# A change to a kernel

A Trainium2 kernel in raw Bass. Each change is traced through the code before it is run; then its result is given, and at the end why.

## The inputs

From the reference program:

~~~python
D_MODEL = 1024
BATCH = 1
SEQ = 512
DEPTH = 2
RET_HEADS = 4
RET_DK = 128
RET_DV = 256
RET_CHUNK = 128
SWA_Q_HEADS = 16
SWA_KV_HEADS = 2
SWA_HEAD_DIM = 64
WINDOW = 128
SWA_BLOCK = 128
D_FF = 2816
ROPE_THETA = 10000.0
NORM_EPS = 1e-6
MAX_POS_OFFSET = 1024
N_MOD = 9
RET_QK_WIDTH = RET_HEADS * RET_DK
RET_V_WIDTH = RET_HEADS * RET_DV
SWA_Q_WIDTH = SWA_Q_HEADS * SWA_HEAD_DIM
SWA_KV_WIDTH = SWA_KV_HEADS * SWA_HEAD_DIM
IN_SPLITS = (RET_QK_WIDTH, RET_QK_WIDTH, RET_V_WIDTH, RET_V_WIDTH, SWA_Q_WIDTH, SWA_KV_WIDTH, SWA_KV_WIDTH, D_MODEL, D_MODEL)
IN_COLS = sum(IN_SPLITS)
kernel_name = 'hybrid_retention_swa_macaron_adaln'
_drawn_inputs = setup_inputs
def setup_inputs(seed: int = 0) -> dict:
    key = jax.random.key(seed)
    ks = jax.random.split(key, 20)
    f32 = jnp.float32
    def dense(k, shape, fan_in, mult=1.0):
        return jax.random.normal(k, shape, f32) * (mult * fan_in ** -0.5)
    def gains(k, shape):
        return 1.0 + 0.05 * jax.random.normal(k, shape, f32)
    x = jax.random.normal(ks[0], (BATCH, SEQ, D_MODEL), f32)
    c = jax.random.normal(ks[1], (BATCH, D_MODEL), f32)
    offset = jax.random.randint(ks[2], (BATCH, 1), 0, MAX_POS_OFFSET, dtype=jnp.int32)
    positions = (offset + jnp.arange(SEQ, dtype=jnp.int32)[None, :]).astype(jnp.int32)
    return {
        'x': x,
        'c': c,
        'positions': positions,
        'norm_ffn1': gains(ks[3], (DEPTH, D_MODEL)),
        'norm_mix': gains(ks[4], (DEPTH, D_MODEL)),
        'norm_ffn2': gains(ks[5], (DEPTH, D_MODEL)),
        'final_norm': gains(ks[6], (D_MODEL,)),
        'w_ada': dense(ks[7], (DEPTH, D_MODEL, N_MOD * D_MODEL), D_MODEL, 0.5),
        'b_ada': 0.02 * jax.random.normal(ks[8], (DEPTH, N_MOD * D_MODEL), f32),
        'ffn1_w_up': dense(ks[9], (DEPTH, D_MODEL, 2 * D_FF), D_MODEL),
        'ffn1_w_down': dense(ks[10], (DEPTH, D_FF, D_MODEL), D_FF),
        'ffn2_w_up': dense(ks[11], (DEPTH, D_MODEL, 2 * D_FF), D_MODEL),
        'ffn2_w_down': dense(ks[12], (DEPTH, D_FF, D_MODEL), D_FF),
        'w_in': dense(ks[13], (DEPTH, D_MODEL, IN_COLS), D_MODEL),
        'sinks': jax.random.normal(ks[14], (DEPTH, SWA_Q_HEADS), f32),
        'w_branch_ret': dense(ks[15], (DEPTH, RET_V_WIDTH, D_MODEL), RET_V_WIDTH),
        'w_branch_swa': dense(ks[16], (DEPTH, SWA_Q_WIDTH, D_MODEL), SWA_Q_WIDTH),
        'w_out': dense(ks[17], (DEPTH, D_MODEL, D_MODEL), D_MODEL),
    }
def setup_inputs(seed=0):
    import zlib
    import numpy as np
    out = dict(_drawn_inputs(seed))
    spreads = {}
    factors = {'norm_ffn1': 5.276, 'norm_mix': 3.673, 'norm_ffn2': 5.129, 'sinks': 38.052}
    for name, (base, spread) in spreads.items():
        noise = np.random.default_rng([zlib.crc32(name.encode()), seed]).standard_normal(out[name].shape)
        drawn = base * np.exp(spread * noise) if base else spread * noise
        out[name] = jnp.asarray(drawn.astype(out[name].dtype))
    for name, factor in factors.items():
        out[name] = (out[name] * factor).astype(out[name].dtype)
    return out
~~~

## The kernel

This version passes the check below. Parts that the changes do not touch are left out, as marked.

~~~python
import numpy as np
import concourse.bass as bass
from concourse import mybir
from contextlib import ExitStack, contextmanager
D, T, DEPTH, P = 1024, 512, 2, 128
FF = 2816
KT = D // P
TT = T // P
FT = FF // P
HALF = FT // 2
RH, DV = 4, 256
QH, HD = 16, 64
EPS = 1e-6
MOD_TILES = 9 * KT
RQ, RK, RG, SQ, SK, SV, GR, GS = 0, 4, 16, 24, 32, 33, 34, 42
RV_COL = 1024
UP_UNIT, DOWN_UNIT = KT * P, HALF * P
HALF_PAIRS = HALF + KT // 2
# ... lines 19 to 22 left out
HEAD0 = V0 + V_PAIRS
GATE_S0 = HEAD0 + 3 * RH
GATE_R0 = GATE_S0 + KT
OUT0 = GATE_R0 + KT
FFN2 = OUT0 + KT // 2
LAYER_PAIRS = FFN2 + FFN_PAIRS
# ... lines 29 to 36 stand in the diff
LAYER_SPLITS = 4 * KT
LAYER_ROPES = 1 + 4 * RH
LAYER_SIDES = 1 + 6 * RH
ADDED = KT - 2
H_IN_A = 2 * KT - HALF
LAYER_SHIFTS = 10
LAYER_USED = 2 + (KT - 1) + 2
LAG, SPREAD_AT = 3, 2
# ... lines 45 to 57 left out
K_ID, K_COL = 0, P
K_FOLD = K_COL + 8
K_DECAY = K_FOLD + P
# ... lines 61 to 84 left out
def decoder(nc, x, c, positions, norm_ffn1, norm_mix, norm_ffn2, final_norm, w_ada, b_ada,
            ffn1_w_up, ffn1_w_down, ffn2_w_up, ffn2_w_down, w_in, sinks, w_branch_ret,
            w_branch_swa, w_out, consts, out):
    F, R, I32 = mybir.dt.float32, mybir.dt.float32r, mybir.dt.int32
    ACT, ALU, AX = mybir.ActivationFunctionType, mybir.AluOpType, mybir.AxisListType
    ctx = ExitStack()
    with ctx:
        def sb(name, shape, dtype):
            return ctx.enter_context(nc.sbuf_tensor("sb_" + name, shape, dtype))
        def sem(name):
            return ctx.enter_context(nc.semaphore(name))
        XV = sb("x_or_values", [P, KT, T], F)
        Hhi, Hlo = sb("h_hi", [P, KT, T], R), sb("h_lo", [P, KT, T], R)
        Ahi, Alo = sb("a_hi", [P, 2 * KT, T], R), sb("a_lo", [P, 2 * KT, T], R)
        raw = [sb(f"raw{s}", [P, DOWN_UNIT], F) for s in range(2)]
        Whi = [sb(f"w_hi{s}", [P, DOWN_UNIT], R) for s in range(2)]
        Wlo = [sb(f"w_lo{s}", [P, DOWN_UNIT], R) for s in range(2)]
        K = sb("consts", [P, K_DECAY + 3 * D], F)
# ... lines 103 to 107 left out
        mod = sb("mod", [P, MOD_TILES], F)
        gain = sb("gain", [P, KT], F)
        half_gate = sb("half_gate", [P, KT], F)
        sink = sb("sinks", [P, DEPTH * QH], F)
        sm = sb("small", [P, 128], F)
        scratch = sb("scratch", [P, 12544], F)
        ret_last = sb("ret_last", [P, 2 * P], F)
        def view(at, n):
            return scratch[:, at:at + n]
        squares = view(0, 1024).rearrange("p (s t) -> p s t", s=2)
        square_sum = view(1024, T)
# ... lines 119 to 125 stand in the diff
        shift_acc = [view(10496 + P * n, P) for n in range(4)]
        rstd_row = view(3584, 512)
        side, work = view(6400, 512), view(6912, 512)
        tbuf = [view(7424 + 512 * s, 512) for s in range(3)]
        xtok = view(0, 4096).rearrange("p (t d) -> p t d", d=D)
        vec_rows = view(6400, 384).rearrange("p (a c) -> p a c", c=P)
        xn = [xtok[:, :, P * k:P * (k + 1)] for k in range(KT)]
# ... lines 133 to 150 left out
        ident, ones = K[:, K_ID:K_ID + P], K[:, K_COL + 4:K_COL + 5]
        fold_rows = K[:, K_FOLD:K_FOLD + P]
        rstd = sm[:, 0:16]
# ... lines 154 to 158 left out
        shift_col = sm[:, 112:116]
        pA = [ctx.enter_context(nc.psum_tensor(f"ps_proj{s}", [P, T], F)) for s in range(2)]
        pM = ctx.enter_context(nc.psum_tensor("ps_mid", [P, 4, T], F))
        pO = ctx.enter_context(nc.psum_tensor("ps_o", [P, T], F))
        pS = ctx.enter_context(nc.psum_tensor("ps_small", [P, T], F))
# ... lines 164 to 171 stand in the diff
        hi_ready, lo_ready = sem("hi_ready"), sem("lo_ready")
        unit_done = sem("unit_done")
        bank_free = [sem("bank_free0"), sem("bank_free1")]
        first_in = [sem(f"first_in{n}") for n in range(2 * KT)]
# ... lines 176 to 181 stand in the diff
        cols_ps, cols_done, c_done = sem("cols_ps"), sem("cols_done"), sem("c_done")
        xt_ps, xt_done = sem("xt_ps"), sem("xt_done")
        pos_in, pos_done, ang_done_r, ang_done_s, tables_done = sem("pos_in"), sem("pos_done"), sem("ang_done_r"), sem("ang_done_s"), sem("tables_done")
        sq_total, sums_done = sem("sq_total"), sem("sums_done")
        sq_ready, sq_used, ss_ready, rstd_ready, rb_ready = sem("sq_ready"), sem("sq_used"), sem("ss_ready"), sem("rstd_ready"), sem("rb_ready")
        gain_ready, gx_hi, gx_lo, h_used = sem("gain_ready"), sem("gx_hi"), sem("gx_lo"), sem("h_used")
        shift_in = [sem("shift_in0"), sem("shift_in1")]
        shift_read, shift_made, shift_ps, shift_cols, scaled = sem("shift_read"), sem("shift_made"), sem("shift_ps"), sem("shift_cols"), sem("scaled")
        row_ready = sem("row_ready")
        key_biased, sv_biased, sv_ps = sem("key_biased"), sem("sv_biased"), sem("sv_ps")
        t_ready, split_hi, split_lo = sem("t_ready"), sem("split_hi"), sem("split_lo")
        act_hi, act_lo = sem("act_hi"), sem("act_lo")
        x_out, x_back = sem("x_out"), sem("x_back")
        v_ps, v_mean, v_done = sem("v_ps"), sem("v_mean"), sem("v_done")
        sv_done, k_zero, k_done = sem("sv_done"), sem("k_zero"), sem("k_done")
        v_hi_done, s_hi_done, s_lo_done = sem("v_hi_done"), sem("s_hi_done"), sem("s_lo_done")
        swapped, rope_done = sem("swapped"), sem("rope_done")
        key_in, head_in, own_copied = sem("key_in"), sem("head_in"), sem("own_copied")
        scores, masked, max_ready, exp_ready, p_ready = sem("scores"), sem("masked"), sem("max_ready"), sem("exp_ready"), sem("p_ready")
        pt_ps, pt_done, o_ps, o_hi, o_done = (sem(n) for n in ("pt_ps", "pt_done", "o_ps", "o_hi", "o_done"))
        st_ps, st_done, y_ps, ysq, ysum, y_free, var_ps, var_done = (sem(n) for n in ("st_ps", "st_done", "y_ps", "ysq", "ysum", "y_free", "var_ps", "var_done"))
        mg_ready, mg_hi, mg_lo = sem("mg_ready"), sem("mg_hi"), sem("mg_lo")
        z_ready, y_first, y_last, o_first, o_last, stored = (sem(n) for n in ("z_ready", "y_first", "y_last", "o_first", "o_last", "stored"))
        carrier = {"sp": sem("sp_carrier"), "pool": sem("pool_carrier"), "dve": sem("dve_carrier")}
        dve_step, act_step, pool_step = sem("dve_step"), sem("act_step"), sem("pool_step")
        up_v = [w.rearrange("l (k p) (g m c) -> l g m p k c", p=P, g=2, c=P) for w in (ffn1_w_up, ffn2_w_up)]
# ... lines 208 to 213 left out
        class Steps:
            def __init__(self, eng, own):
                self.eng, self.sem, self.base, self.n, self.made = eng, own, 0, 0, 0
            def mark(self, ins):
                ins.then_inc(self.sem, 1)
                self.n += 1
                self.made += 1
            def wait(self):
                self.eng.wait_ge(self.sem, self.base + self.n)
# ... lines 223 to 231 left out
        def pair_no(l, off):
            return l * LAYER_PAIRS + off
# ... lines 234 to 251 left out
        def stage_no(l, name):
            return 3 * l + STAGE[name]
        def shift_no(l, name):
            return LAYER_SHIFTS * l + SHIFT_NO[name]
        def normalised(name, k):
# ... lines 257 to 262 stand in the diff
            else:
                if l < DEPTH - 1:
                    work()
        def in_last_layer(eng, l, work):
            if l > DEPTH - 2:
                work()
        block = ctx.enter_context(nc.Block())
        def angles(eng, st, col, n, ang, tmp):
            def op(out, in0, *a):
                st.mark(eng.tensor_scalar(out, in0, *a))
                st.wait()
# ... lines 274 to 276 left out
            for part in (C1, C2, C3):
                op(tmp, n, part, None, ALU.mult)
                st.mark(eng.tensor_tensor(ang, ang, tmp, ALU.subtract))
                st.wait()
            return eng.tensor_scalar(ang, ang, float(np.float32(-3.1415925)), float(np.float32(3.1415925)), ALU.max, ALU.min)
        @block.sync
        def _(sp):
            sp.dma_start(K[:, 0:K_DECAY], consts[:, 0:K_DECAY]).then_inc(const_in, 16)
            sp.dma_start(vec_rows[0:8, 0, :], c.rearrange("b (k p) -> (b k) p", p=P)).then_inc(const_in, 16)
            def load(b, s, src, k=KT, carried=False):
                sp.wait_ge(lo_ready, 2 * b + s + 1)
                if carried:
                    sp.sem_inc(carrier["sp"], 1)
                sp.dma_start(raw[s][:, 0:k * P].rearrange("p (k c) -> p k c", k=src.shape[1]), src).then_inc(landed[s], 16)
            def shift_load(l, name, p, srcs):
                for s in range(2):
                    sp.wait_ge(shift_made, shift_no(l, name) + 2 * p + s - 1)
                    sp.sem_inc(carrier["sp"], 1)
# ... lines 295 to 299 left out
            def ffn_loads(l, f, half):
                name, first = FFN[f]
                b0 = pair_no(l, first + half * HALF_PAIRS)
                def up(i, b, carried=False):
                    for s in range(2):
                        load(b, s, up_v[f][l, s, HALF * half + i], carried=carried)
# ... lines 306 to 313 stand in the diff
                    shift_load(l, "mix", 0, (in_v[l, SK], in_v[l, SV]))
                with sp.Fori(1 if half else 3, HALF) as i:
                    up(i, b0 + i)
                if half and f:
                    next_shift_load(l, 1)
                with sp.Fori(0, KT // 2) as j:
                    for s in range(2):
                        load(b0 + HALF + j, s, down_v[f][l, half, 2 * j + s], HALF)
            def tables():
# ... lines 323 to 343 stand in the diff
                load(pair_no(l, KV_PAIR), 1, in_v[l, SV])
                for j in range(2 * V_PAIRS):
                    if j == 4:
                        sp.wait_ge(sq_ready, 3 * KT * l + 2 * KT)
                        sp.dma_start(x_spill, XV[:, :, :].rearrange("p k t -> p (k t)")).then_inc(x_out, 16)
# ... lines 349 to 362 left out
                sp.sem_inc(carrier["sp"], 1)
# ... lines 364 to 384 left out
        def _(pool):
# ... lines 386 to 471 left out
        def _(act):
# ... lines 473 to 480 left out
            def split_weights(b, s, n):
                act.wait_ge(landed[s], 16 * (b + 1))
                act.wait_ge(unit_done, 2 * b + s + 1)
                act.activation(Whi[s][:, 0:n], raw[s][:, 0:n], ACT.Copy).then_inc(hi_ready, 1)
# ... lines 485 to 498 left out
            def load_job(l, q):
                for s in range(2):
                    act.wait_ge(ada_used, 2 * job_no(l, q) + s + 1)
                    act.dma_start(ada_raw[s], ada_v[l, q, s]).then_inc(ada_in[s], 16)
# ... lines 503 to 525 left out
            def first_pairs(l, f, load):
                name, first = FFN[f]
                b0, g0, a0 = pair_no(l, first), gated_no(l, first), FT * (2 * l + f)
                def gate(p):
                    act.wait_ge(scaled, 4 * l + 2 * f + p + 1)
                    act.wait_ge(bank_free[1], g0 + p + 1)
                    act.activation(side, work, ACT.Silu, bias=shift_col[:, 2 * p:2 * p + 1]).then_inc(bank_free[0], 1)
                def rest(p):
                    act.wait_ge(bank_free[1], g0 + p + 2)
                    act.activation(Ahi[:, p, :], work, ACT.Copy).then_inc(act_hi, 1)
                def hi(*ks):
# ... lines 537 to 551 left out
                split_weights(b0 + 2, 1, UP_UNIT)
                rest(1)
                split_weights(b0 + 3, 0, UP_UNIT)
            def ffn(l, f):
                name, first = FFN[f]
                for half in range(2):
# ... lines 558 to 568 stand in the diff
                            load(l, i)
                        split_weights(b + 1, 1, n_next)
                        act.wait_ge(bank_free[1], g + 2)
                        act.activation(Ahi[:, i, :], work, ACT.Copy).then_inc(act_hi, 1)
                    if half == 0:
                        if f:
                            first_pairs(l, f, lambda: None)
                        else:
# ... lines 577 to 584 stand in the diff
                        with act.Fori(3, HALF - 1) as i:
                            up(i, UP_UNIT, job)
                        up(HALF - 1, DOWN_UNIT, None if f else (lambda l, i: load_job(l, q0 + i - 1)))
                    else:
                        own = None if f else (lambda l, i: load_job(l, q0 + i))
                        up(0, UP_UNIT, (lambda l, i: load_next_layers_job(l, FIRST_JOBS)) if f else own)
# ... lines 591 to 624 left out
            def copy_own(no, w, half):
                blocks = pM[:, 0:2, :].rearrange("p a (n b j) -> p a n b j", n=2, b=2)
                act.wait_ge(scores, no + 1)
                if half:
                    act.activation(weights[w], blocks[:, :, :, 1, :], ACT.Copy).then_inc(own_copied, 1)
                else:
                    act.activation(weights[w][:, :, 1, :], blocks[:, :, 1, 1, :], ACT.Copy).then_inc(own_copied, 1)
# ... lines 632 to 639 left out
            def swa_out(no, tile):
                act.wait_ge(o_ps, no + 1)
                act.activation(Ahi[:, KT + tile, :], pO[:, :], ACT.Copy).then_inc(o_hi, 1)
            def values_hi(l, i):
                act.wait_ge(y_ps, RH * l + i + 1)
                act.activation(v_hi[:, 0:TT - 1], V[:, bass.ds(i, 1), 0:TT - 1, :].rearrange("p h t e -> p (h t) e"), ACT.Copy).then_inc(v_hi_done, 1)
            def decayed_hi(no, part):
                n = RET_SPLIT[part]
                w, at = T - P * n, RET_AT[n][1]
                act.wait_ge(st_done, RET_PARTS * no + part + 1)
                act.activation(s_hi[:, part, 0:w], ret_s[RET_TO[n]][:, at:at + w], ACT.Copy).then_inc(s_hi_done, 1)
            def ret_hi(l, k):
                act.wait_ge(t_ready, LAYER_SPLITS * l + NORM_SPLIT["ret"] + k + 1)
                act.activation(Ahi[:, k, :], tbuf[0], ACT.Copy).then_inc(split_hi, 1)
            act.wait_ge(x_in, 16)
            for t in range(TT):
# ... lines 656 to 675 stand in the diff
                def hi(*ks):
                    for k in ks:
                        norm_hi(l, "mix", k, b)
                split_weights(b + 1, 0, UP_UNIT)
                hi(0)
# ... lines 681 to 687 left out
                act.wait_ge(bank_free[1], gated_no(l, KV_PAIR) + 2)
                act.activation(rk, rk, ACT.Identity, bias=shift_col[:, 1:2]).then_inc(sv_biased, 1)
                def key_swap():
                    act.wait_ge(bank_free[0], gated_no(l, KV_PAIR) + 2)
                    act.activation(rq, rq, ACT.Identity, bias=shift_col[:, 0:1]).then_inc(key_biased, 1)
# ... lines 693 to 804 left out
        def _(dve):
# ... lines 806 to 816 left out
            def split_weights(b, s, n):
                dve.wait_ge(hi_ready, 2 * b + s + 1)
                dve.tensor_tensor(Wlo[s][:, 0:n], raw[s][:, 0:n], Whi[s][:, 0:n].bitcast(F), ALU.subtract).then_inc(lo_ready, 1)
            def ada_sum_job(l, q, slot):
                no = job_no(l, q)
                for k in range(KT):
# ... lines 823 to 827 left out
                    else:
                        ins = dve.scalar_tensor_tensor(ada_acc, ada_raw[s][:, k % 4, :], col, ada_acc, ALU.mult, ALU.add)
# ... lines 830 to 840 left out
            def ada_store(fold, q, n, bias):
                dve.wait_ge(ada_fold, fold + 1)
                for a in range(4):
                    rows = slice(32 * a, 32 * (a + 1))
# ... lines 845 to 888 left out
            def norm_lo(l, name, k):
                hi, lo = normalised(name, k)
# ... lines 891 to 897 left out
            def first_pairs(l, f):
                name, first = FFN[f]
                b0, g0, a0 = pair_no(l, first), gated_no(l, first), FT * (2 * l + f)
# ... lines 901 to 914 left out
                def tile(k):
                    norm_tile(l, name, k)
                def lo(k):
# ... lines 918 to 949 left out
            def add_gated(s, g, b, m):
                dve.wait_ge(unit_done, 2 * b + s + 3)
                dve.scalar_tensor_tensor(XV[:, m, :], pA[s][:, :], half_gate[:, bass.ds(m, 1)], XV[:, m, :],
                                         ALU.mult, ALU.add).then_inc(bank_free[s], 1)
            def halve_gate(l, name):
                at = MOD_COL[name] + 2 * KT
                dve.wait_ge(mod_done, fold_no(l, {"ffn1": GATE_FOLD, "mix": MIX_FOLD, "ffn2": REST_FOLD}[name]) + 2)
                st.mark(dve.tensor_scalar(half_gate[:, :], mod[:, at:at + KT], 0.5, None, ALU.mult))
                st.wait()
                dve.sem_inc(carrier["dve"], 1)
            def ffn(l, f):
                name, first = FFN[f]
                for half in range(2):
# ... lines 963 to 976 stand in the diff
                        if jobs:
                            jobs(i)
                    def own_job(n):
                        n = HALF_JOBS * half + n
                        ada_sum_job(l, FIRST_JOBS + n, n)
# ... lines 982 to 984 left out
                    if half == 0:
                        if f:
                            first_pairs(l, f)
                        else:
                            if l > 0:
                                made = st.made
# ... lines 991 to 998 stand in the diff
                        up(2, UP_UNIT, job, False)
                        with st.loop(3, HALF - 1, 0) as i:
                            up(i, UP_UNIT, job)
                        up(HALF - 1, DOWN_UNIT, None if f else (lambda n: own_job(n - 1)))
                        if f == 0:
# ... lines 1004 to 1050 left out
            def rope(no, side_no, ps, cos, sin, outs, s=None):
                dve.wait_ge(swapped, side_no + 1)
                dve.wait_ge(rope_done, no + 1)
                first = dve.tensor_tensor(work, ps[:, :], cos[:, :], ALU.mult)
# ... lines 1055 to 1063 left out
            def maxima(no, l, i, t, half, w):
# ... lines 1065 to 1083 left out
                st.wait()
                dve.tensor_tensor(two(sink_d[w]), two(neg_m[w]), neg_sink, ALU.subtract).then_inc(max_ready, 1)
            def normalise(no, w):
                dve.wait_ge(exp_ready, no + 1)
                st.mark(dve.tensor_tensor(rden[w], row_sum[w], exp_sink[w], ALU.add))
                st.wait()
                st.mark(dve.reciprocal(rden[w], rden[w]))
                st.wait()
                p = probs[w][:, 0:T].rearrange("p (n k) -> p n k", n=4)
                dve.tensor_tensor(p, p, rden[w].unsqueeze(2).broadcast_to([P, 4, P]), ALU.mult).then_inc(p_ready, 1)
            def probs_out(no, half):
                turned = pM[:, 2, :].rearrange("p (a n i) -> p a n i", a=2, n=2)
# ... lines 1096 to 1103 left out
            def swa_out(no, tile):
                dve.wait_ge(o_hi, no + 1)
                dve.tensor_tensor(Alo[:, KT + tile, :], pO[:, :], Ahi[:, KT + tile, :].bitcast(F), ALU.subtract).then_inc(o_done, 1)
            def first_columns(n, at):
                dve.wait_ge(first_used, KT * (n + 1))
                dve.tensor_copy(first_row[n], row_banks[n]).then_inc(row_copied, 1)
# ... lines 1110 to 1116 stand in the diff
                    dve.wait_ge(xt_ps, k + 1)
# ... lines 1118 to 1143 stand in the diff
                def lo(k):
                    norm_lo(l, "mix", k)
                def scaled_unit(s, to):
                    dve.wait_ge(unit_done, 2 * b + s + 3)
                    dve.tensor_tensor(to, pA[s][:, :], rstd_row, ALU.mult).then_inc(bank_free[s], 1)
# ... lines 1149 to 1336 left out
            dve.wait_ge(rstd_ready, 4 * DEPTH + 1)
            for n in range(TT):
                dve.wait_ge(y_first, n + 1)
                dve.tensor_scalar(out_tok[:, n, 0:T], pM[:, n, :], rstd[:, n:n + 1], None, ALU.mult).then_inc(o_first, 1)
        @block.tensor
        def _(pe):
            pe.sem_inc(unit_done, 2)
            pe.sem_inc(y_ps, 1)
            pe.wait_ge(const_in, 16 * 2)
            pe.transpose(pO[:, 0:KT], vec_rows[0:KT, 0, :], ident[0:KT, 0:KT]).then_inc(c_ps, 1)
            pe.wait_ge(c_done, 1)
            def first_rows(n):
                tile, k, bank = first_raw[n % FIRST_BUFS], n % KT, row_banks[n // KT]
                col = c_act[:, k:k + 1].broadcast_to([P, 32])
                pe.wait_ge(first_in[n], 16)
                for a in range(ROW_GROUPS):
                    last = pe.matmul(bank[32 * a:32 * (a + 1), :], col, tile[:, 256 * a:256 * (a + 1)], start=(k == 0), stop=(k == KT - 1))
                last.then_inc(first_used, 1)
# ... lines 1355 to 1364 stand in the diff
                    pe.wait_ge(xt_done, k - 3)
# ... lines 1366 to 1373 stand in the diff
                last = pe.transpose(pS[:, 64 + MOD_TILES * n:64 + MOD_TILES * (n + 1)], vec_rows[0:MOD_TILES, 1 + n, :],
                                    ident[0:MOD_TILES, 0:MOD_TILES])
            last.then_inc(cols_ps, 1)
            def turn_squares(no):
                pe.wait_ge(sq_total, no + 1)
# ... lines 1379 to 1393 left out
            def product(bank, s, k, hi, lo, first, last):
                w = slice(P * k, P * (k + 1))
                pe.matmul(bank, Whi[s][:, w], hi, start=first, stop=False)
                pe.matmul(bank, Whi[s][:, w], lo, start=False, stop=False)
                return pe.matmul(bank, Wlo[s][:, w], hi, start=False, stop=last)
# ... lines 1399 to 1405 left out
            def unit(b, g, s, tiles, at=0, n=KT, waits={}, used=(), after={}, bank=None, freed=None):
                start_unit(b, g if freed is None else freed, s)
                bank = pA[s][:, :] if bank is None else bank
                for k in range(n):
                    if k in waits:
                        pe.wait_ge(*waits[k])
                    last = product(bank, s, k, *tiles(at + k), k == 0, k == n - 1)
                    if k in used:
                        last.then_inc(h_used, 1)
                    if k in after:
                        after[k]()
                last.then_inc(unit_done, 1)
# ... lines 1418 to 1422 left out
            def first_pair(l, name, b, g, used=(), between=None):
                no = stage_no(l, name)
                def spread():
                    spread_rstd(4 * l + NORM_NO[name], pO, 0).then_inc(rb_ready, 1)
                unit(b, g, 0, h_tile, waits={k: (gx_lo, KT * no + k + 1) for k in range(KT)}, after={4: lambda: turn_squares(no)})
# ... lines 1428 to 1433 left out
            def fold_jobs(fold, end, slot, n):
                pe.wait_ge(ada_part_done, end)
                pe.matmul(pC[:, 0:8 * n], fold_rows, ada_part[:, 8 * slot:8 * (slot + n)], start=True, stop=True).then_inc(ada_fold, 1)
            def spread_rstd(no, bank, at):
                pe.wait_ge(rstd_ready, no + 1)
# ... lines 1439 to 1471 stand in the diff
                    b0, g0 = pair_no(l, first + half * HALF_PAIRS), gated_no(l, first + half * HALF_PAIRS)
                    a0 = FT * (2 * l + f) + HALF * half
                    q0 = FIRST_JOBS + HALF_JOBS * half
                    def tile(k):
                        return normalised(name, k)
                    def deferred_pairs():
                        first_pair(l, name, b0, g0)
                        for s in range(2):
                            unit(b0 + 1, g0 + 1, s, h_tile, used=range(H_IN_A, KT - 1) if s else (), bank=pair_banks[1][s], freed=g0)
# ... lines 1481 to 1508 stand in the diff
                    def down(j, between=lambda: None):
                        for s in range(2):
                            unit(b0 + HALF + j, g0 + HALF + j, s, a_tile, 0, HALF,
                                 {0: (act_lo, a0 + HALF), HALF - 1: (act_lo, a0 + HALF + 1)})
                            if s == 0:
# ... lines 1514 to 1738 left out
~~~

## The check

Each version is built for the chip and then run in the instruction-level simulator with its race detector on. The run must end, and the outputs must be finite and agree with the reference within bounds. A version can fail by a data race, a semaphore race, a deadlock, NaN or inf, wrong values, a read of memory that it has not written, or a refusal by the build. The simulator fills memory that was never written with NaN and refuses most reads of bytes that still belong to an earlier tile.

## Change 1, to the kernel above

~~~diff
--- before.py
+++ after.py
@@ -29,8 +29,7 @@
 UNGATED = V_PAIRS
 LAYER_GATED = LAYER_PAIRS - UNGATED
 JOBS, FIRST_JOBS = 36, 8
-FIRST_BUFS, FIRST_AHEAD, ROWS_BETWEEN = 9, 3, (3, 6)
-ROW_GROUPS = 4
+FIRST_BUFS, ROW_GROUPS, XN_DVE = 9, 4, 4
 HALF_JOBS = (JOBS - FIRST_JOBS) // 2
 GATE_JOBS, MIX_JOBS = HALF - 2, HALF + 4
 FOLDS = 4
@@ -119,7 +118,7 @@
         merged_ret = view(0, 4096).rearrange("p (k t) -> p k t", t=T)
         ada_raw = [view(at, 1024).rearrange("p (k c) -> p k c", c=256) for at in (4096, 5120)]
         ada_acc = view(6144, 256)
-        first_row = [view(7424 + 256 * n, 256) for n in range(2)]
+        first_row, early_row = [view(7424 + 256 * n, 256) for n in range(2)], view(7936, 256)
         ada_turned = view(8960, 256)
         ada_part = view(9216, 8 * 28)
         shift_raw = [view(at, UP_UNIT) for at in (9472, 11008)]
@@ -164,8 +163,10 @@
         last_banks = [pA[0], pA[1], pO, pS]
         pC, pU = pM[:, 3, :], pM[:, 2, :]
         row_banks, turn_banks = [pM[:, 2, 0:256], pM[:, 1, 0:256]], [pA[0], pA[1], pM[:, 0, :], pO]
+        row_turns = [pA[0][:, 0:256], pM[:, 1, 256:512]]
+        early_sums, early_turns = pM[:, 3, 0:256], pM[:, 3, 256:512]
         pair_banks = [pA, [pM[:, 0, :], pM[:, 1, :]]]
-        xn_banks = [bank.rearrange("p (t i) -> p t i", t=TT) for bank in (pM[:, 0, :], pO[:, :], pA[1][:, :], pS[:, :], pM[:, 2, :], pM[:, 3, :], pM[:, 0, :], pO[:, :])]
+        xn_banks = [(pM[:, 0, :], pO, pS, pM[:, 3, :], pM[:, 2, :])[k % 5][:, :].rearrange("p (t i) -> p t i", t=TT) for k in range(KT)]
         x_spill = nc.dram_tensor("x_spill", [P, KT * T], F, kind="Internal").ap()
         const_in, vec_in, x_in, tables_in = sem("const_in"), sem("vec_in"), sem("x_in"), sem("tables_in")
         landed = [sem("landed0"), sem("landed1")]
@@ -176,6 +177,8 @@
         first_used, row_copied, row_turned, scale_mod, first_mod = (
             sem(n) for n in ("first_used", "row_copied", "row_turned", "scale_mod", "first_mod"))
         c_ps, ssq_done, xs_done, xn_ps = sem("c_ps"), sem("ssq_done"), sem("xs_done"), sem("xn_ps")
+        xn_dve, xn_act, early_hi, early_lo = sem("xn_dve"), sem("xn_act"), sem("early_hi"), sem("early_lo")
+        early_ps, early_copied, early_turned, early_col = sem("early_ps"), sem("early_copied"), sem("early_turned"), sem("early_col")
         ada_in, ada_used, ada_step = [sem("ada_in0"), sem("ada_in1")], sem("ada_used"), sem("ada_step")
         ada_turn, ada_part_done = sem("ada_turn"), sem("ada_part_done")
         ada_fold, mod_done = sem("ada_fold"), sem("mod_done")
@@ -257,6 +260,10 @@
             if name != "mix" and k < H_IN_A:
                 return Ahi[:, HALF + k, :], Alo[:, HALF + k, :]
             return Hhi[:, k, :], Hlo[:, k, :]
+        def unshifted(k):
+            return (Hhi[:, k, :], Hlo[:, k, :]) if k < H_IN_A else (Ahi[:, HALF - KT + k, :], Alo[:, HALF - KT + k, :])
+        def by_block(a):
+            return a.rearrange("p (t i) -> p t i", t=TT)
         def in_next_layer(eng, l, f, work):
             if f == 0:
                 work()
@@ -306,8 +313,8 @@
                 if f or half:
                     up(0, b0, True)
                 if half == 0:
-                    for p in range(2):
-                        up(p + 1, b0 + p + 1, True)
+                    for p in range(1, 3) if f else (2,):
+                        up(p, b0 + p, True)
                 elif f:
                     next_shift_load(l, 0)
                 else:
@@ -323,21 +330,23 @@
                 sp.dma_start(K[:, K_DECAY:K_ALL], consts[:, K_DECAY:]).then_inc(tables_in, 16)
                 sp.dma_start(sink[:, :], sinks.rearrange("l h -> (l h)").unsqueeze(0).broadcast_to([P, DEPTH * QH])).then_inc(tables_in, 16)
             for n in range(2 * KT):
-                if n == FIRST_AHEAD:
+                if n == 1:
                     sp.dma_start(xtok[:, :, :], x[0].rearrange("(t p) d -> p t d", p=P)).then_inc(x_in, 16)
-                if n == KT:
                     for s in range(2):
                         load(0, s, up_v[0][0, s, 0])
                 at = D if n < KT else 0
                 if n >= FIRST_BUFS:
                     sp.wait_ge(first_used, n - FIRST_BUFS + 1)
                 sp.dma_start(first_raw[n % FIRST_BUFS], w_ada[0][P * (n % KT):P * (n % KT + 1), at:at + D]).then_inc(first_in[n], 16)
+            for s in range(2):
+                load(1, s, up_v[0][0, s, 1])
             sp.wait_ge(first_used, 2 * KT - 1)
             tables()
             with sp.Fori(0, DEPTH) as l:
                 with sp.If(l > 0):
-                    for s in range(2):
-                        load(pair_no(l, 0), s, up_v[0][l, s, 0], carried=True)
+                    for p in range(2):
+                        for s in range(2):
+                            load(pair_no(l, p), s, up_v[0][l, s, p], carried=True)
                 ffn_loads(l, 0, 0)
                 ffn_loads(l, 0, 1)
                 load(pair_no(l, KV_PAIR), 0, in_v[l, SK])
@@ -558,11 +567,30 @@
                     b0, g0 = pair_no(l, first + half * HALF_PAIRS), gated_no(l, first + half * HALF_PAIRS)
                     a0 = FT * (2 * l + f) + HALF * half
                     q0 = FIRST_JOBS + HALF_JOBS * half
-                    def up(i, n_next, load=None, split_first=True):
+                    def shifted_hi(ks):
+                        for k in ks:
+                            if k < XN_DVE:
+                                act.wait_ge(xn_dve, k + 1)
+                            else:
+                                act.wait_ge(xn_act, k - XN_DVE + 1)
+                            act.activation(by_block(normalised("ffn1", k)[0]), xn[k], ACT.Identity, bias=mod[:, k:k + 1]).then_inc(split_hi, 1)
+                    def first_up():
+                        act.wait_ge(first_mod, 1)
+                        shifted_hi(range(H_IN_A))
+                        split_weights(1, 0, UP_UNIT)
+                        act.wait_ge(unit_done, 4)
+                        shifted_hi(range(H_IN_A, KT))
+                        act.wait_ge(early_col, 1)
+                        act.wait_ge(bank_free[1], 1)
+                        act.activation(side, pA[0][:, :], ACT.Silu, bias=shift_col[:, 0:1]).then_inc(bank_free[0], 1)
+                        split_weights(1, 1, UP_UNIT)
+                        act.wait_ge(bank_free[1], 2)
+                        act.activation(Ahi[:, 0, :], work, ACT.Copy).then_inc(act_hi, 1)
+                    def up(i, n_next, load=None, split_first=True, bank=pA[0][:, :]):
                         b, g = b0 + i, g0 + i
                         act.wait_ge(unit_done, 2 * b + 3)
                         act.wait_ge(bank_free[1], g + 1)
-                        act.activation(side, pA[0][:, :], ACT.Silu).then_inc(bank_free[0], 1)
+                        act.activation(side, bank, ACT.Silu).then_inc(bank_free[0], 1)
                         if split_first:
                             split_weights(b + 1, 0, n_next)
                         if load:
@@ -577,8 +605,8 @@
                             if l > 0:
                                 first_pairs(l, f, lambda: None)
                             if l < 1:
-                                up(0, UP_UNIT)
-                                up(1, UP_UNIT, lambda l, i: load_job(l, q0))
+                                first_up()
+                                up(1, UP_UNIT, lambda l, i: load_job(l, q0), bank=pair_banks[1][0])
                                 split_weights(b0 + 3, 0, UP_UNIT)
                         job = (lambda l, i: load_next_layers_job(l, i - 2)) if f else (lambda l, i: load_job(l, q0 + i - 1))
                         up(2, UP_UNIT, job, False)
@@ -656,20 +684,18 @@
                 act.activation(Hhi[:, 2 * t:2 * t + 2, :].rearrange("p a t -> p (a t)"), xtok[:, t, :], ACT.Square,
                                accum_out=ssq[:, t:t + 1]).then_inc(ssq_done, 1)
             act.dma_start(pos_i[:, :], positions.broadcast_to([P, T])).then_inc(pos_in, 16)
+            for s in range(2):
+                split_weights(0, s, UP_UNIT)
             act.wait_ge(xt_ps, KT)
             act.wait_ge(rstd_ready, 1)
-            for t in range(TT):
+            for t in range(1, TT):
                 act.activation(xtok[:, t, :], xtok[:, t, :], ACT.Copy, scale=rstd[:, t:t + 1]).then_inc(xs_done, 1)
-            for s in range(2):
-                split_weights(0, s, UP_UNIT)
             act.wait_ge(gain_ready, 1)
             for k in range(KT):
                 act.wait_ge(xn_ps, k + 1)
-                act.activation(xn[k], xn_banks[k], ACT.Copy, scale=gain[:, k:k + 1]).then_inc(t_ready, 1)
-            for k in range(KT):
-                act.wait_ge(first_mod, 1)
-                act.wait_ge(t_ready, k + 1)
-                act.activation(normalised("ffn1", k)[0].rearrange("p (t i) -> p t i", t=TT), xn[k], ACT.Identity, bias=mod[:, k:k + 1]).then_inc(split_hi, 1)
+                act.activation(by_block(unshifted(k)[0]), xn_banks[k], ACT.Copy, scale=gain[:, k:k + 1]).then_inc(early_hi, 1)
+                if k >= XN_DVE:
+                    act.activation(xn[k], xn_banks[k], ACT.Copy, scale=gain[:, k:k + 1]).then_inc(xn_act, 1)
             for l in range(DEPTH):
                 ffn(l, 0)
                 b = pair_no(l, KV_PAIR)
@@ -963,14 +989,37 @@
                     b0, g0 = pair_no(l, first + half * HALF_PAIRS), gated_no(l, first + half * HALF_PAIRS)
                     a0 = FT * (2 * l + f) + HALF * half
                     q0 = FIRST_JOBS + HALF_JOBS * half
-                    def up(i, n_next, jobs=None, split_first=True):
+                    def shifted_lo(ks):
+                        for k in ks:
+                            hi, lo = normalised("ffn1", k)
+                            dve.wait_ge(split_hi, k + 1)
+                            dve.scalar_tensor_tensor(by_block(lo), xn[k], mod[:, k:k + 1], by_block(hi).bitcast(F), ALU.add, ALU.subtract).then_inc(split_lo, 1)
+                    def first_up():
+                        shifted_lo(range(H_IN_A))
+                        split_weights(1, 0, UP_UNIT)
+                        dve.wait_ge(early_ps, 1)
+                        dve.tensor_copy(early_row, early_sums).then_inc(early_copied, 1)
+                        shifted_lo(range(H_IN_A, KT - 1))
+                        dve.wait_ge(early_turned, 1)
+                        by_group = early_turns.rearrange("p (s a r) -> p s a r", s=2, a=ROW_GROUPS)[:, :, :, 0]
+                        dve.reduce_sum(shift_col[:, 0:2], by_group, AX.X).then_inc(early_col, 1)
+                        shifted_lo((KT - 1,))
+                        dve.wait_ge(unit_done, 4)
+                        dve.wait_ge(bank_free[0], 2)
+                        dve.wait_ge(act_lo, 1)
+                        dve.wait_ge(early_col, 1)
+                        dve.scalar_tensor_tensor(work, pA[1][:, :], shift_col[:, 1:2], side, ALU.add, ALU.mult).then_inc(bank_free[1], 1)
+                        split_weights(1, 1, UP_UNIT)
+                        dve.wait_ge(act_hi, 1)
+                        dve.tensor_tensor(Alo[:, 0, :], work, Ahi[:, 0, :].bitcast(F), ALU.subtract).then_inc(act_lo, 1)
+                    def up(i, n_next, jobs=None, split_first=True, bank=pA[1][:, :]):
                         b, g = b0 + i, g0 + i
                         if split_first:
                             split_weights(b + 1, 0, n_next)
                         dve.wait_ge(unit_done, 2 * b + 4)
                         dve.wait_ge(bank_free[0], g + 2)
                         dve.wait_ge(act_lo, a0 + i + 1)
-                        dve.tensor_tensor(work, side, pA[1][:, :], ALU.mult).then_inc(bank_free[1], 1)
+                        dve.tensor_tensor(work, side, bank, ALU.mult).then_inc(bank_free[1], 1)
                         split_weights(b + 1, 1, n_next)
                         dve.wait_ge(act_hi, a0 + i + 1)
                         dve.tensor_tensor(Alo[:, i, :], work, Ahi[:, i, :].bitcast(F), ALU.subtract).then_inc(act_lo, 1)
@@ -991,8 +1040,8 @@
                                 first_pairs(l, f)
                                 assert st.made - made == FIRST_PAIR_STEPS
                             if l < 1:
-                                up(0, UP_UNIT)
-                                up(1, UP_UNIT)
+                                first_up()
+                                up(1, UP_UNIT, bank=pair_banks[1][1])
                                 split_weights(b0 + 3, 0, UP_UNIT)
                                 own_job(0)
                         job = (lambda n: next_layers_job(n - 2)) if f else (lambda n: own_job(n - 1))
@@ -1110,7 +1159,7 @@
                 dve.wait_ge(row_turned, n + 1)
                 def by_group(a):
                     return a.rearrange("p (a j) -> p a j", a=ROW_GROUPS)
-                turned = pA[0][:, 0:256].rearrange("p (j a r) -> p a j r", j=2, a=ROW_GROUPS)[:, :, :, 0]
+                turned = row_turns[n].rearrange("p (j a r) -> p a j r", j=2, a=ROW_GROUPS)[:, :, :, 0]
                 return dve.tensor_tensor(by_group(mod[:, at:at + KT]), turned, by_group(vcols[:, 64 + at:64 + at + KT]), ALU.add)
             def copy_x(ks):
                 for k in ks:
@@ -1118,26 +1167,34 @@
                     dve.tensor_copy(XV[:, k, :], turn_banks[k % 4][:, :]).then_inc(xt_done, 1)
             copy_x(range(KT - 3))
             rstd_of(TT, 1.0 / D, ssq_done, TT, sums=ssq)
+            dve.wait_ge(xt_ps, KT)
+            dve.wait_ge(rstd_ready, 1)
+            dve.tensor_scalar(xtok[:, 0, :], xtok[:, 0, :], rstd[:, 0:1], None, ALU.mult).then_inc(xs_done, 1)
             copy_x(range(KT - 3, KT))
+            for s in range(2):
+                split_weights(0, s, UP_UNIT)
             dve.wait_ge(cols_ps, 1)
             dve.tensor_copy(vcols[:, :], pS[:, 0:64 + 2 * MOD_TILES]).then_inc(cols_done, 1)
             dve.wait_ge(cols_done, 1)
             first_columns(0, KT).then_inc(scale_mod, 1)
             dve.wait_ge(scale_mod, 1)
             gain_of(0, "ffn1", 0)
-            for s in range(2):
-                split_weights(0, s, UP_UNIT)
+            dve.wait_ge(gain_ready, 1)
+            for k in range(KT):
+                hi, lo = unshifted(k)
+                dve.wait_ge(early_hi, k + 1)
+                dve.scalar_tensor_tensor(by_block(lo), xn_banks[k], gain[:, k:k + 1], by_block(hi).bitcast(F), ALU.mult, ALU.subtract).then_inc(early_lo, 1)
+                if k < XN_DVE:
+                    dve.tensor_scalar(xn[k], xn_banks[k], gain[:, k:k + 1], None, ALU.mult).then_inc(xn_dve, 1)
             first_columns(1, 0).then_inc(first_mod, 1)
             dve.wait_ge(first_mod, 1)
-            for k in range(KT):
-                hi, lo = (a.rearrange("p (t i) -> p t i", t=TT) for a in normalised("ffn1", k))
-                dve.wait_ge(split_hi, k + 1)
-                dve.scalar_tensor_tensor(lo, xn[k], mod[:, k:k + 1], hi.bitcast(F), ALU.add, ALU.subtract).then_inc(split_lo, 1)
-            dve.wait_ge(tables_in, 32)
-            st.mark(dve.tensor_scalar(sink[:, :], sink[:, :], -1.0, None, ALU.mult))
-            st.wait()
+            dve.sem_inc(t_ready, KT)
             for l in range(DEPTH):
                 ffn(l, 0)
+                if l == 0:
+                    dve.wait_ge(tables_in, 32)
+                    st.mark(dve.tensor_scalar(sink[:, :], sink[:, :], -1.0, None, ALU.mult))
+                    st.wait()
                 b, g = pair_no(l, KV_PAIR), gated_no(l, KV_PAIR)
                 def tile(k):
                     norm_tile(l, "mix", k)
@@ -1355,10 +1412,9 @@
             def turn_rows(n):
                 pe.wait_ge(row_copied, n + 1)
                 for j in range(2):
-                    last = pe.transpose(pA[0][:, P * j:P * (j + 1)], first_row[n][:, P * j:P * (j + 1)], ident)
+                    last = pe.transpose(row_turns[n][:, P * j:P * (j + 1)], first_row[n][:, P * j:P * (j + 1)], ident)
                 last.then_inc(row_turned, 1)
-            for k in range(FIRST_AHEAD):
-                first_rows(k)
+            first_rows(0)
             pe.wait_ge(x_in, 16)
             for k in range(KT):
                 if k >= 4:
@@ -1366,8 +1422,6 @@
                 for t in range(TT):
                     last = pe.transpose(turn_banks[k % 4][:, P * t:P * (t + 1)], xtok[:, t, P * k:P * (k + 1)], ident)
                 last.then_inc(xt_ps, 1)
-                if k in ROWS_BETWEEN:
-                    first_rows(FIRST_AHEAD + ROWS_BETWEEN.index(k))
             pe.wait_ge(vec_in, 16 * (4 + DEPTH))
             pe.transpose(pS[:, 0:64], vec_rows[0:64, 0, :], ident[0:64, 0:64])
             for n in range(DEPTH):
@@ -1439,33 +1493,42 @@
                 for t in range(TT):
                     last = pe.transpose(bank[:, P * t:P * (t + 1)], rstd[:, at + t:at + t + 1].broadcast_to([P, P]), ident)
                 return last
-            def idle(n):
-                for _ in range(n):
-                    pe.matmul(pM[:, 0, :], ident, XV[:, 0, :], start=True, stop=True)
+            def idle():
+                pe.matmul(row_turns[1], ident, K[:, 0:256], start=True, stop=True)
             def normed(k):
-                if k == 3:
+                if k == 2:
                     pe.wait_ge(cols_done, 1)
-                elif k >= 6:
-                    pe.wait_ge(t_ready, k - 5)
+                elif k >= 5:
+                    pe.wait_ge(early_hi, k - 4)
+                    pe.wait_ge(xn_dve, k - 4)
                 for t in range(TT):
                     last = pe.transpose(xn_banks[k][:, t, :], xn[k][:, t, :], ident)
                 last.then_inc(xn_ps, 1)
-            for k in range(FIRST_AHEAD + len(ROWS_BETWEEN), KT):
+            def shift_partials(s):
+                for part in (Whi[s], Wlo[s]):
+                    for k in range(KT):
+                        rows, w = slice(32 * (k % 4), 32 * (k % 4 + 1)), slice(P * k, P * (k + 1))
+                        last = pe.matmul(early_sums[rows, P * s:P * (s + 1)], mod[:, k:k + 1].broadcast_to([P, 32]), part[:, w].bitcast(F),
+                                         start=(part is Whi[s] and k < 4), stop=(part is Wlo[s] and k >= 4))
+                return last
+            def turn_early():
+                pe.wait_ge(early_copied, 1)
+                for s in range(2):
+                    last = pe.transpose(early_turns[:, P * s:P * (s + 1)], early_row[:, P * s:P * (s + 1)], ident)
+                last.then_inc(early_turned, 1)
+            for k in range(1, 6):
                 first_rows(k)
+                idle()
+            pe.wait_ge(xt_done, KT)
+            pe.wait_ge(xs_done, TT)
+            for k in range(4):
+                normed(k)
+            for k in range(6, KT):
+                first_rows(k)
+                idle()
             pe.sem_inc(rb_ready, 1)
-            pe.wait_ge(xt_done, KT)
             turn_rows(0)
-            pe.wait_ge(xs_done, TT)
-            for k in range(KT - 2):
-                normed(k)
-            for k in range(KT):
-                first_rows(KT + k)
-                if k < 2:
-                    normed(KT - 2 + k)
-            pe.wait_ge(scale_mod, 1)
-            turn_rows(1)
-            pe.wait_ge(t_ready, KT)
-            idle(1)
+            normed(4)
             def ffn(l, f):
                 name, first = FFN[f]
                 for half in range(2):
@@ -1481,28 +1544,39 @@
                         waits = {k: (split_lo, LAYER_SPLITS * l + NORM_SPLIT[name] + k + 1) for k in range(KT)}
                         unit(b0 + 2, g0 + 2, 0, tile, waits=waits, freed=g0 + 1)
                         unit(b0 + 2, g0 + 2, 1, tile, freed=g0 + 1)
-                    def pair_by_tile():
+                    def first_pairs_by_tile():
                         for s in range(2):
                             start_unit(b0, g0, s)
+                        between = {1: (0,), 2: (1,), 3: (2, 3), 4: (4, 5), 5: (6, 7)}
                         for k in range(KT + LAG):
                             if k < KT:
-                                pe.wait_ge(split_lo, k + 1)
-                                last = product(pA[0][:, :], 0, k, *tile(k), k == 0, k == KT - 1)
-                                if k == KT - 1:
-                                    last.then_inc(unit_done, 1)
+                                pe.wait_ge(early_lo, k + 1)
+                                product(pA[0][:, :], 0, k, *unshifted(k), k == 0, k == KT - 1)
                             if k >= LAG:
-                                last = product(pA[1][:, :], 1, k - LAG, *tile(k - LAG), k == LAG, k == KT + LAG - 1)
+                                last = product(pA[1][:, :], 1, k - LAG, *unshifted(k - LAG), k == LAG, k == KT + LAG - 1)
+                            if 1 <= k <= 3:
+                                normed(4 + k)
+                            for n in between.get(k, ()):
+                                first_rows(KT + n)
+                            if k == 6:
+                                turn_rows(1)
+                            if k == KT:
+                                pe.wait_ge(first_mod, 1)
+                                shift_partials(0).then_inc(unit_done, 1)
+                                shift_partials(1).then_inc(early_ps, 1)
                         last.then_inc(unit_done, 1)
+                        waits = {k: (split_lo, k + 1) for k in range(KT)}
+                        unit(b0 + 1, g0 + 1, 0, tile, waits=waits, after={2: turn_early}, bank=pair_banks[1][0], freed=g0)
+                        unit(b0 + 1, g0 + 1, 1, tile, bank=pair_banks[1][1], freed=g0)
+                        for s in range(2):
+                            unit(b0 + 2, g0 + 2, s, tile, freed=g0 + 1)
                     if half == 0:
                         if f:
                             deferred_pairs()
                         elif l > 0:
                             deferred_pairs()
                         else:
-                            pair_by_tile()
-                            for p in range(1, 3):
-                                for s in range(2):
-                                    unit(b0 + p, g0 + p, s, tile)
+                            first_pairs_by_tile()
                     with pe.Fori(0 if half else 3, HALF) as i:
                         for s in range(2):
                             unit(b0 + i, g0 + i, s, tile)
~~~

### Trace

1. Hunks in order.
- Constants: `FIRST_AHEAD` and `ROWS_BETWEEN` go; `XN_DVE = 4`.
- `early_row`: scratch 7936..8191.
- PSUM views: `row_turns` = pA[0][:, 0:256], pM1[256:512]; `early_sums` and `early_turns` in pM3; `xn_banks` for k = 0..7 are pM0, pO, pS, pM3, pM2, pM0, pO, pS (pMn is `pM[:, n, :]`).
- Eight new semaphores.
- `unshifted`, `by_block`.
- SP `ffn_loads`: pair 1 of the first FFN leaves.
- SP prologue: x and pair 0 load at n = 1, pair 1 after the loop.
- ACT `shifted_hi`, `first_up`, `bank` argument, and the call site.
- ACT prologue: earlier split, scaling of t = 1..3, `early_hi`, `xn_act`.
- DVE `shifted_lo`, `first_up`, call site, `row_turns[n]`.
- DVE prologue: scaling of t = 0, `early_lo`, `xn_dve`, `t_ready` += 8, sink negation moved.
- PE: `turn_rows`, `first_rows(0)`, `idle`, `normed`, `shift_partials`, `turn_early`, `first_pairs_by_tile`.

2. SP loads. `load(1, s)` waits `lo_ready` ≥ 3 and 4. `load(0, 1)` needs 2 before any split, so a seed of 2 is implied; the seeding line is left out. The DVE prologue splits give 3 and 4. Pairs 0, 1, 2 each load once per layer, and `landed[s]` keeps 16·(b+1). For n = 9..15 the load needs `first_used` ≥ 1..7, met by the early rows.

3. Prologue progress. PE's `first_rows(1..5)` need only SP. `xt_done` 8 and `xs_done` 4 (one from DVE, three from ACT) need `xt_ps` 8 and `rstd_ready`, and ACT's three also `landed` of pair 0; 4 is the full count. `normed(2)` needs `cols_done`, which DVE gives before `row_copied`, `row_turned` and `gain_of`. ACT's reads of the banks start only after `gain_ready`, that is after `turn_rows(0)`, which PE reaches after `normed(0..3)`. `normed(5..7)` wait `early_hi` and `xn_dve` ≥ 1, 2, 3, produced from k = 0..2. No cycle forms.

4. Can `normed(4)` overwrite pM2 (`row_banks[0]`) early? `turn_rows(0)` waits `row_copied` 1, the completion of DVE's copy from that bank. `normed(2)` into pS waits `cols_done`; pM0 and pO as `turn_banks` are freed by `xt_done` ≥ 8. All three are ordered.

5. `idle()` writes pM1[256:512] with `start=True`; pM1 holds `row_banks[1]` in columns 0:256. All idle calls precede `first_rows(8)`, so no open group loses its bits. The open group of rows 1..7 is in pM2, another bank.

6. `unshifted`: HALF = 11, H_IN_A = 5. k = 0..4 use Hhi 0..4; k = 5..7 use Ahi 8, 9, 10. `normalised("ffn1")` uses Ahi 11..15 for k < 5 and Hhi 5..7 otherwise. The sets are disjoint. Ahi 8..10 are rewritten by `up(8..10)`, long after `unit_done` 4.

7. The readers of `xn_banks[k]`. ACT:
`act.activation(by_block(unshifted(k)[0]), xn_banks[k], ...).then_inc(early_hi, 1)`, then for k ≥ 4, with no wait between,
`act.activation(xn[k], xn_banks[k], ...).then_inc(xn_act, 1)`.
DVE: `dve.wait_ge(early_hi, k + 1)`, then `scalar_tensor_tensor(by_block(lo), xn_banks[k], ...)`.
For k = 0..3 ACT reads once and DVE reads after that completes. For k = 4 (pM2): `early_hi` reaches 5 at the end of ACT's first read; ACT's second read starts then, and DVE's read is released by that same increment. Does anything keep the two apart? DVE never waits on `xn_act`; ACT waits only on `xn_ps`. Both cover the whole bank on all 128 partitions. The Trainium skill, page "PSUM — Partial Sum Buffer", states that any two of the three engines on one bank × quadrant at once collide, a ScalarE read against a VectorE read included, with wrong data for the readers. The same holds for k = 5 (pM0), 6 (pO), 7 (pS). In the old code only ACT read these banks. This is an unordered bank pair. Both sides are reads, and whether the detector reports a read pair, the Trainium skill does not say.

8. Writes after ACT's second read. `unit(b0 + 1, ..., 0)` writes pM0 after waiting `split_lo` ≥ 1, which follows `split_hi`, issued behind `act.wait_ge(xn_dve, 1)` only. But ACT's second read at k = 5 precedes its first read at k = 6, which increments `early_hi` 7; DVE passes that to `early_lo` 7, and PE waits for it. The same page gives the ScalarE queue as strict FIFO, and no wait on this path names `xn_act`, so the order leans on in-order completion. ACT's write of `xn[k]` follows `xn_ps` k+1, after the transposes that read it.

9. pM3: DVE's last read is the `xn_dve` instruction at k = 3; `shift_partials` writes it after `first_mod`, incremented later by DVE. No PE wait names `xn_dve` 4 (`normed(7)` waits for 3). DVE's in-order queue carries the order, of the same kind as step 8.

10. `shift_partials` accumulation. For s = 0, k = 0..3 start one quadrant each; later matmuls add. For s = 1, `start=True` clears the bits of the bank × quadrant, but group 0 has finished and its data stay. `mod[:, 0:8]` is written by `first_columns(1, 0)` before `first_mod`. Operands are both fp32 through `bitcast(F)`, outputs start at partitions 0/32/64/96. After transposition, column 128s + 32a holds partial a; `reduce_sum` over a gives the bias W·shift. The values agree with hi + lo.

11. `turn_rows(1)` at k = 6 writes pM1[256:512] after `row_copied` 2. DVE gives that after its early loop, which needs `xn_ps` 8 (PE at k = 3), and after `first_used` 16 (k = 5). PE at k = 7 needs `early_lo` 8, already given. `first_mod` follows `row_turned` 2. No deadlock here.

12. `unit_done`: seed 2; 3 after `shift_partials(0)`, 4 on the last pA[1] product, issued after both partial sums. ACT's `split_weights(1, 0)` waits 3, `(1, 1)` waits 4, so Whi[s] is free. In pair 1, PE needs `lo_ready` 5, `split_lo` 1..3, then `turn_early` needs `early_copied`; DVE gives these before `shifted_lo(5, 6)`, whose `split_hi` 6, 7 need `unit_done` 4 and ACT's own `xn_act` 2, 3. `early_turned` then arrives. ACT's Silu waits `early_col`. `start_unit` is left out, so the `freed` arithmetic cannot be traced. `early_row` lies in `tbuf[1]`, whose other users are left out.

13. `t_ready` += 8 replaces eight ACT increments; the sink negation still precedes the mixer.

14. Weighing. No cycle, wrong count or wrong value shows in the printed lines. Step 7 finds DVE released by ACT's first read onto the same bank as ACT's second read for k = 4..7, with no ordering line on any schedule; steps 8 and 9 are FIFO-carried orders. The bank conflict at pM2 is met first. The forecast is a data race, with the reservation that a detector ignoring read pairs would let the version pass.

Verdict before the run: it fails with a data race (chance of passing: 42 in 100).

### Result

The version failed with a data race.

~~~text
PsumBankConflict: PSUM bank conflict (core 0): DVE READ(ps_mid) and the earlier Activation READ(ps_mid) both use PSUM bank 4, partitions 0-31, and nothing orders them: the earlier instruction is Activation instruction #23 and engine DVE is only synchronized with Activation instructions through #22.
Prior Instruction I-1583 : ACT Activation out=[dt.float32@sb_scratch_set+512:[[12544, 128], [1024, 4], [1, 128]]] in=[dt.float32@ps_mid_set+1024:[[2048, 128], [1, 512]], 0, dt.float32@sb_gain_set+4:[[8, 128], [1, 1]], 0] func=ActivationFunctionType.Copy  update:S[xn_act]++1
Current Instruction I-4543 : DVE TensorScalarPtr wait:S[early_hi]>=5 out=[dt.float32r@sb_h_lo_set+2048:[[4096, 128], [1, 512]]] in=[dt.float32@ps_mid_set+1024:[[2048, 128], [1, 512]], dt.float32@sb_gain_set+4:[[8, 128], [1, 1]], dt.float32@sb_h_hi_set+2048:[[4096, 128], [1, 512]]] op0=AluOpType.mult reverse0=False op1=AluOpType.subtract reverse1=False apply_transpose=False is_tensor_scalar_addr=False is_scalar_tensor_tensor=True is_tensor_tensor_scan=False negate_second_output=False  update:S[early_lo]++1
~~~

## Trying a fix

Step 7 found this fault: the earlier READ is ACT's `xn[k]` copy, #23, incrementing `xn_act`; DVE's `early_hi` ≥ 5 reaches only #22. Bank 4 is pM2 at k = 4. DVE must also wait for the matching `xn_act`, which covers k = 4 to 7.

~~~diff
--- before.py
+++ after.py
@@ -1184,4 +1184,6 @@
                 hi, lo = unshifted(k)
                 dve.wait_ge(early_hi, k + 1)
+                if k >= XN_DVE:
+                    dve.wait_ge(xn_act, k - XN_DVE + 1)
                 dve.scalar_tensor_tensor(by_block(lo), xn_banks[k], gain[:, k:k + 1], by_block(hi).bitcast(F), ALU.mult, ALU.subtract).then_inc(early_lo, 1)
                 if k < XN_DVE:
~~~

For k = 4..7 DVE waits for `xn_act` 1..4, so both ACT reads finish before DVE reads the bank. `early_lo` then also carries ACT's second reads to PE. No cycle forms: ACT's loop waits only on `xn_ps`, and `normed(5..7)` need counts 1..3 of `early_hi` and `xn_dve` and stand behind `early_lo` 2..4, which the new wait does not hold back. No count changes. The remaining risk is a second fault behind this one, in `start_unit`'s left-out arithmetic or in another user of the scratch columns of `early_row`. Chance of passing: 77 in 100.

The patched version passed the check.

The run confirms that the wait on `xn_act` orders DVE behind ACT's second read for k = 4..7; the patched version was not run on a chip. This cures the fault: both engines still read the bank, now in turn. It gives up only the overlap of those two reads, and the whole change stays. The forecast's worry about `start_unit` and `early_row` rested on left-out lines; the check passed with both as they were.

## Why change 1 failed

The rule that decides the case comes from the Trainium skill, "PSUM — Partial Sum Buffer": two engines on one bank × quadrant collide, read against read included. A chip can be harmed too, where the two reads overlap in time: the page reports `PSUM_COLLISION` and wrong data for colliding readers. In the kernel before the change ACT alone read `xn_banks`, and DVE took `xn[k]` from SBUF.

The trace in hindsight. Step 7 decided it, with the right pair, bank and `early_hi` value of 5. One detail of step 8 is false: the `split_hi` increments stand behind `act.wait_ge(first_mod, 1)` in `first_up` as well, not behind `act.wait_ge(xn_dve, 1)` only; its conclusion holds, since `first_mod` too carries ACT's second read of pM0, at k = 5, only through in-order completion. The result settles the doubt of step 7: the detector reports a read pair. The orders of steps 8 and 9 are not what the message reports. In the patched version `early_lo` for k ≥ 4 follows `xn_act`, so step 8's path is carried by semaphores; step 9's order, through `first_mod` behind later DVE instructions, stands unchanged and passed, which settles nothing for the chip. Step 2 inferred the `lo_ready` seed from left-out lines; step 12 left `start_unit` and the users of `tbuf[1]` untraced.

To carry over. When a change gives one PSUM bank readers on both ScalarE and VectorE, check every pair of accesses that share a quadrant: the count the second engine waits for must come from the first engine's last access before that read, or from something ordered after it, since two reads collide as well.
